# A change to a kernel

A Trainium2 kernel in raw Bass. Each change is traced through the code before it is run; then its result is given, and at the end why.

## The inputs

From the reference program:

~~~python
D_MODEL = 1024
BATCH = 1
SEQ = 256
DEPTH = 1
CHUNK = 64
D_RNN = 1024
RNN_BLOCKS = 16
RNN_BLOCK_DIM = D_RNN // RNN_BLOCKS
CONV_WIDTH = 4
LRU_C = 8.0
N_HEADS = 16
N_KV_HEADS = 4
HEAD_DIM = 64
D_ATTN = N_HEADS * HEAD_DIM
D_KV = N_KV_HEADS * HEAD_DIM
IDX_HEADS = 8
IDX_DIM = 64
TOPK_MAX = 256
D_FF = 4 * D_MODEL
N_BRANCHES = 2
EPS = 1e-6
SPLITS = (D_RNN, D_RNN, D_ATTN, D_KV, D_KV, IDX_HEADS * IDX_DIM, IDX_DIM, IDX_HEADS, N_BRANCHES * D_MODEL)
D_IN = D_RNN + D_RNN + D_ATTN + D_KV + D_KV + IDX_HEADS * IDX_DIM + IDX_DIM + IDX_HEADS + N_BRANCHES * D_MODEL
ATTN_HEADS = 4
QK_DIM = 64
V_DIM = 2 * QK_DIM
ATTN_WIDTH = ATTN_HEADS * V_DIM
ROPE_DIM = QK_DIM // 4
ROPE_THETA = 500000.0
Q_BLOCK = 128
HYENA_WIDTH = D_MODEL // 2
HYENA_ORDER = 2
FILTER_BANDS = 16
FILTER_EMB = 2 * FILTER_BANDS + 1
FILTER_HIDDEN = 64
DECAY_TARGET = 1e-2
FAST_DECAY_PCT = 0.3
SLOW_DECAY_PCT = 1.5
Q_COLS = ATTN_HEADS * 2 * QK_DIM
K_COLS = ATTN_HEADS * 2 * QK_DIM
def setup_inputs(seed=0):
    out = dict(first_inputs(seed))
    for name, value in second_inputs(seed + 1).items():
        if name != "x":
            out[name + "_2"] = value
    return out
def setup_inputs(seed=0):
    import zlib
    import numpy as np
    out = dict(_drawn_inputs(seed))
    spreads = {}
    factors = {'norm1_w': 2.788,
     'rg_ba': 8.0,
     'rg_bx': 8.0,
     'q_norm_w': 8.0,
     'k_norm_w': 8.0,
     'idx_k_norm_w': 3.891,
     'gate_b': 8.0,
     'norm2_w': 2.713,
     'norm1_g_2': 6.416,
     'short_conv_b_2': 8.0,
     'q_norm_g_2': 35.842,
     'k_norm_g_2': 42.098,
     'lambda_q1_2': 64.0,
     'lambda_k1_2': 32.542,
     'lambda_q2_2': 6.429,
     'lambda_k2_2': 200.0,
     'subln_g_2': 58.568,
     'filt_w1_2': 3.664,
     'filt_b1_2': 8.0,
     'filt_w2_2': 3.409,
     'filt_b2_2': 8.0,
     'filt_w3_2': 3.402,
     'filt_b3_2': 8.0,
     'filt_w_out_2': 3.257,
     'filt_freq_2': 8.0,
     'norm2_g_2': 23.841}
    for name, (base, spread) in spreads.items():
        noise = np.random.default_rng([zlib.crc32(name.encode()), seed]).standard_normal(out[name].shape)
        drawn = base * np.exp(spread * noise) if base else spread * noise
        out[name] = __import__('jax').numpy.asarray(drawn.astype(out[name].dtype))
    for name, factor in factors.items():
        out[name] = (out[name] * factor).astype(out[name].dtype)
    return out
~~~

## The kernel

This version passes the check below. Parts that the changes do not touch are left out, as marked.

~~~python
import math
from contextlib import ExitStack
import numpy as np
import concourse.bass as bass
from concourse import mybir
F32 = mybir.dt.float32
F32R = mybir.dt.float32r
ALU = mybir.AluOpType
ACT = mybir.ActivationFunctionType
AX = mybir.AxisListType
P = 128
T = 256
TT = T // P
D = 1024
KD = D // P
# ... lines 16 to 27 left out
UNIT = 4096
RING = 2
PIECE = 4
PIECES = 4
UNIT_PIECES = UNIT // (PIECE * P)
# ... lines 33 to 97 left out
def two_layers(nc, I, table, cols, out):
    with ExitStack() as ctx:
        sems = {}
        def S(name):
            if name not in sems:
                sems[name] = ctx.enter_context(nc.semaphore(name.replace(" ", "_")))
            return sems[name]
# ... lines 105 to 111 left out
        xT, hT = xh[:, 0:KD, :], xh[:, KD:2 * KD, :]
        with nc.sbuf_tensor("parts", [P, 8192], F32R) as parts:
            pass
        parts_room = sb("parts_room", [P, 8192])
        h_part = [parts[:, i * KD * T:(i + 1) * KD * T].rearrange("p (k t) -> p k t", k=KD) for i in range(2)]
        w_part = [parts[:, 4096 + i * 2048:6144 + i * 2048].rearrange("p (b k c) -> p b k c", b=PIECES, k=PIECE)
# ... lines 118 to 252 left out
        L2 = len(units)
# ... lines 254 to 258 left out
        MOE = len(units)
        MOE_UNITS = 3 * KD
        decay_end = cols["decay"][0] + cols["decay"][1]
        moe_room = [cst[:, decay_end - UNIT:decay_end], ring[:, (L2 + 10) % RING, :], ring[:, (L2 + 11) % RING, :],
                    area(19968, UNIT), xh.rearrange("p k t -> p (k t)"), parts_room[:, 0:UNIT],
                    parts_room[:, UNIT:2 * UNIT], area(0, UNIT)]
        MOE_RING = len(moe_room)
        loaded = [S(f"ring slot {s} loaded") for s in range(RING)]
        last_loaded = {L2 + 12 + i: S(f"last unit {i} loaded") for i in range(2)}
        moe_loaded = [S(f"expert ring slot {s} loaded") for s in range(MOE_RING)]
        def moe_slot(u):
            return moe_room[u % MOE_RING].rearrange("p (e c) -> p e c", e=GROUP)
        def slot_view(n, k):
            room = parts_room[:, (n - L2 - 12) * UNIT:(n - L2 - 11) * UNIT] if n in last_loaded else ring[:, n % RING, :]
            return room.rearrange("p (k c) -> p k c", k=k)
# ... lines 274 to 279 stand in the diff
            return ap.rearrange("(r c) -> r c", c=P)
        vec_loads = []
        for name, key in (("norm1", "norm1_w"), ("conv_b", "conv_b"), ("ba", "rg_ba"), ("bx", "rg_bx"), ("lam", "rg_lambda"),
                          ("norm2", "norm2_w"), ("norm1_2", "norm1_g_2"), ("norm2_2", "norm2_g_2"),
                          ("sconv_b", "short_conv_b_2")):
            vec_loads.append((name, rows(I[key][0])))
        for name, key in (("conv_w", "conv_w"), ("gate_b", "gate_b"), ("sconv_w", "short_conv_w_2")):
            vec_loads.append((name, I[key][0].rearrange("j (r c) -> (j r) c", c=P)))
        for name, key in (("qn", "q_norm_w"), ("kn", "k_norm_w"), ("ikn", "idx_k_norm_w"), ("qn2", "q_norm_g_2"),
                          ("kn2", "k_norm_g_2"), ("fb1", "filt_b1_2"), ("fb2", "filt_b2_2"), ("fb3", "filt_b3_2"),
                          ("freq", "filt_freq_2")):
            vec_loads.append((name, I[key]))
        vec_loads.append(("subln", I["subln_g_2"]))
        vec_loads = ([v for v in vec_loads if VEC[v[0]] < ROWS_A], [v for v in vec_loads if VEC[v[0]] >= ROWS_A])
        block = ctx.enter_context(nc.Block())
        use = [0] * 8
        bank_of, dense_at, used_at = {}, {}, {}
        seq = {"bank": 0, "dense": 0}
        def done(job):
            return S(dense_at[job][0]), dense_at[job][1]
        split_halves = [(n, h) for n in range(6, 12) for h in range(2)]
        LATE = len(split_halves)
        split_halves += [(n, h) for n in (14, 15, 16, 17) for h in range(2)]
        HALF_PIECES = 2 * KD // PIECE
        first_piece = {nh: HALF_PIECES * s for s, nh in enumerate(split_halves)}
# ... lines 305 to 311 stand in the diff
        def _(pe):
            def take(b, job):
                if use[b]:
                    pe.wait_ge(emptied[b], use[b])
                use[b] += 1
                bank_of[job] = (b, use[b])
                return bank[b]
            def wait_taken(job):
                b, n = bank_of[job]
                pe.wait_ge(emptied[b], n)
            def mm(o, l, r, first=True, last=True):
                return nc.tensor.matmul(o, lhsT=l, rhs=r, start=first, stop=last)
            def slot_ready(n):
                if n in last_loaded:
                    pe.wait_ge(last_loaded[n], 16)
                    return
                pe.wait_ge(loaded[n % RING], 16 * (n // RING + 1))
            def dense_bank(job):
                b = seq["bank"] % 4
                seq["bank"] += 1
                return take(b, job)
            def dense_done(ins, job):
                seq["dense"] += 1
                dense_at[job] = ("dense", seq["dense"])
                used_at[job[0]] = ("dense", seq["dense"])
                ins.then_inc(S("dense"), 1)
            def dense(n, h, src, nk=8):
                if h == 0:
                    slot_ready(n)
                w = slot_view(n, nk)
                ps = dense_bank((n, h))
                for t in range(2):
                    for k in range(nk):
                        c = (2 * h + t) * P
                        last = mm(ps[:, t * T:t * T + T], w[:, k, c:c + P], src[:, k, :], k == 0, k == nk - 1)
                dense_done(last, (n, h))
            def dense_split(n, h, h_set):
                ps = dense_bank((n, h))
                for t in range(2):
                    for q in range(KD // PIECE):
                        p = first_piece[(n, h)] + 2 * t + q
                        pe.wait_ge(S("pieces split"), p + 1)
                        for k in range(PIECE):
                            kk = PIECE * q + k
                            if t == 0:
                                pe.wait_ge(S("h split"), KD * h_set + kk + 1)
                            for m, (a, b) in enumerate(((0, 0), (0, 1), (1, 0))):
                                last = mm(ps[:, t * T:t * T + T], w_part[a][:, p % PIECES, k, :], h_part[b][:, kk, :],
# ... lines 360 to 365 stand in the diff
                ps = bank[bank_of[(n, h)][0]]
                o = ps[:, t * T:t * T + hi - lo] if hi - lo == T else ps[:, :]
                for k in range(KD):
                    last = mm(o, src[:, k, t * P:t * P + P], w[:, k, lo:hi], k == 0, k == KD - 1)
                return last
            def norm_stats(n):
                ps = take(5, ("stats", n))
                for k in range(KD):
                    pe.wait_ge(S("squares"), n * KD + k + 1)
                    last = mm(ps[:, 0:T], mean_d, hT[:, k, :], k == 0, k == KD - 1)
                last.then_inc(S("norm stats"), 1)
            def head_stats(i, n=512):
                ps = take(7, ("heads", i))
                pe.wait_ge(S("head squares"), i + 1)
                mm(ps[:, 0:n], mean_64, sqr[:, i % 2, 0:n]).then_inc(S("head stats"), 1)
            pe.wait_ge(S("tables loaded"), 16)
            pe.wait_ge(S("x loaded"), 16)
            for b in range(4):
                ps = take(4 + b, ("x", b))
                for k in (2 * b, 2 * b + 1):
                    for t in range(TT):
# ... lines 387 to 398 left out
            def filter_layer(l):
# ... lines 400 to 406 left out
                mm(ps[0:64, 0:T], w, src).then_inc(S("filter layer"), 1)
            norm_stats(0)
            pe.wait_ge(S("normed"), KD)
            dense(0, 0, hT)
            turn_vectors(1, ROWS_B)
            filter_layer(0)
            dense_bank((0, 1))
            for t in range(TT):
                last = token_major(0, 1, t, hT, 256, 512)
            dense_done(last, (0, 1))
            pe.wait_ge(S("indexer weights loaded"), 16)
            ps = take(4, "ik")
            for h in range(2):
                for k in range(KD):
                    last = mm(ps[64 * h:64 * h + 64, 0:T], ikiw[:, k, 0:64], hT[:, k, :], k == 0, k == KD - 1)
            last.then_inc(S("ik"), 1)
            ps = take(5, "iw")
            for t in range(TT):
                for k in range(KD):
                    last = mm(ps[:, 8 * t:8 * t + 8], hT[:, k, t * P:t * P + P], ikiw[:, k, 64:72], k == 0, k == KD - 1)
# ... lines 427 to 429 left out
            dense(1, 0, hT)
            head_stats(1, T)
            dense(1, 1, hT)
            filter_layer(2)
            def index_scores(a):
# ... lines 435 to 440 left out
                mm(ps[:, 0:2 * keys], iqT[:, t, q * P:q * P + P], ikpad[:, :, 0:keys]).then_inc(S("index scores"), 1)
            dense(2, 0, hT)
            for a in range(4):
                index_scores(a)
            dense(2, 1, hT)
# ... lines 446 to 448 left out
            dense(3, 0, hT)
            head_stats(3)
            dense(3, 1, hT)
            head_stats(4)
            dense(4, 0, hT)
            head_stats(5)
            dense(4, 1, hT)
            dense(5, 0, hT)
            dense(5, 1, hT)
            def att_scores(a):
# ... lines 459 to 462 left out
                for i in range(2):
                    ps = take(4 + i, ("att", a, i))
                    mm(ps[:, 0:2 * keys], qT[:, 2 * g + i, q * P:q * P + P], kpad[:, g, :, 0:keys])\
# ... lines 466 to 473 left out
            def att_out(a):
# ... lines 475 to 479 left out
                for h in range(2):
                    for kt in range(q + 1):
                        last = mm(ps[64 * h:64 * h + 64, 0:T], vtok[:, kt, g * 64:g * 64 + 64],
# ... lines 483 to 485 left out
            for a in range(8):
                att_scores(a)
                dense_split(*halves.pop(0), 0)
                att_turn(a)
                if a % 2:
                    dense_split(*halves.pop(0), 0)
                att_out(a)
            for k in range(KD):
# ... lines 494 to 497 left out
                mm(ps[:, 0:T], wa[:, k, :], xc[:, k, :])
                mm(ps[:, T:2 * T], wx[:, k, :], xc[:, k, :]).then_inc(S("rg"), 1)
            for a in range(8):
                wait_taken(("out", a))
            for n in (12, 13):
                for h in range(2):
                    dense(n, h, yatt)
            def filters(o):
                for jt in range(2):
                    for d in range(2):
                        ps = take(4 + 2 * jt + d, ("filter out", o, jt, d))
                        c = o * 1024 + d * 512
                        mm(ps[:, :], hid3[0:64, jt * P:jt * P + P], fwo[0:64, c:c + 512]).then_inc(S("filter out"), 1)
            def spectrum(o):
                pe.wait_ge(S("filter halves"), 2 * (o + 1))
                for m in range(5):
                    ps = take((4, 6, 7)[m % 3], ("spec", o, m))
                    src = fdif if m in (2, 3) else fsum
                    for jt in range(2):
                        if m < 4:
                            last = mm(ps[:, :], fwd[:, jt, m * P:m * P + P], src[:, o, jt, :], jt == 0, jt == 1)
                        else:
                            last = mm(ps[0:1, :], fwd[:, jt, T:T + 1], src[:, o, jt, :], jt == 0, jt == 1)
# ... lines 521 to 524 left out
            dense_split(14, 0, 1)
            dense_split(14, 1, 1)
            filters(1)
            dense_split(15, 0, 1)
            dense_split(15, 1, 1)
            pe.wait_ge(S("late tables loaded"), 16)
            spectrum(0)
            dense_split(16, 0, 2)
            dense_split(16, 1, 2)
            spectrum(1)
            dense_split(17, 0, 2)
            dense_split(17, 1, 2)
            norm_stats(1)
            ub = at["ff in"] = list(use)
            with pe.Fori(0, 4, 1) as i:
                for j in range(4):
                    pe.wait_ge(emptied[j], i + ub[j])
                    for t in range(2):
                        for q in range(KD // PIECE):
                            p = 4 * j + 2 * t + q
                            pe.wait_ge(S("pieces split"), i * 16 + (FF_PIECES + p + 1))
                            for k in range(PIECE):
                                kk = PIECE * q + k
                                if p < 2:
                                    pe.wait_ge(S("h split"), 3 * KD + kk + 1)
                                for m, (a, b) in enumerate(((0, 0), (0, 1), (1, 0))):
                                    last = mm(bank[j][:, t * T:t * T + T], w_part[a][:, p % PIECES, k, :], h_part[b][:, kk, :],
                                              kk == 0 and m == 0, kk == KD - 1 and m == 2)
                            last.then_inc(S("pieces used"), 1)
# ... lines 554 to 556 left out
            with pe.Fori(0, 4, 1) as i:
                for c in range(2):
                    pe.wait_ge(emptied[c], i + ub[c])
                    for q in range(UNIT_PIECES):
                        p = UNIT_PIECES * c + q
                        pe.wait_ge(S("pieces split"), i * 16 + (FF_PIECES + FF_IN_PIECES + p + 1))
                        pe.wait_ge(S("hidden split"), 2 * (q + 1))
                        for k in range(PIECE):
                            kk = PIECE * q + k
                            for m, (a, b) in enumerate(((0, 0), (0, 1), (1, 0))):
                                last = mm(bank[c][:, 0:T], w_part[a][:, p % PIECES, k, :], f_part[b][:, kk, :],
                                          kk == 0 and m == 0, kk == 31 and m == 2)
                        last.then_inc(S("pieces used"), 1)
            for b in range(2):
                use[b] += 4
            norm_stats(2)
# ... lines 573 to 579 stand in the diff
                mm(ps[:, :], C("perm"), rot).then_inc(S("rotated"), 1)
            def turn_hy(w):
                pe.wait_ge(S("short conv"), 4 * w + 4)
                for t in range(TT):
                    ps = take(4 + t, ("hy turn", w, t))
                    for k in range(4):
                        last = nc.tensor.transpose(ps[:, k * P:k * P + P], hyc[:, 4 * w + k, t * P:t * P + P], ident)
                    last.then_inc(S("hy turned"), 1)
            def to_freq(o, banks):
                for t in range(TT):
                    if o == 0:
                        wait_taken(("hy turn", 0, t))
                    else:
                        wait_taken(("hy time", 0, t))
                for m in range(2):
                    for part in range(2):
                        ps = take(banks[m][part], ("freq", o, m, part))
                        for t in range(TT):
                            c = part * T + m * P
                            last = mm(ps[:, :], fwd[:, t, c:c + P], ztok[:, t, :], t == 0, t == 1)
                        last.then_inc(S("freq"), 1)
            def to_time(o, banks):
                pe.wait_ge(S("products"), 2 * (o + 1))
                for t in range(2):
                    ps = take(banks[t], ("hy time", o, t))
                    if o == 0:
                        for m in range(4):
                            last = mm(ps[:, :], inv[:, m, t * P:t * P + P], ya[:, m, :], m == 0, m == 3)
                    else:
                        for c in range(2):
                            for m in range(4):
# ... lines 611 to 636 stand in the diff
                pe.wait_ge(S("heads roped"), 4)
                ps = take(4, ("att2", a))
                mm(ps[:, :], q2[:, h, q * P:q * P + P], kpad2[:, h, :, :]).then_inc(S("att2 scores"), 1)
            def att2_turn(a):
                pe.wait_ge(S("probs2"), a + 1)
                ps = take(5, ("turn2", a))
                for kt in range(TT):
                    last = nc.tensor.transpose(ps[:, kt * P:kt * P + P], prob2[:, 0, kt * P:kt * P + P], ident)
                last.then_inc(S("probs2 turned"), 1)
            def att2_out(h):
                wait_taken(("turn2", 2 * h + 1))
                for t in range(TT):
                    wait_taken((L2 + 5, t))
                ps = dense_bank(("out2", h))
                for kt in range(TT):
                    last = mm(ps[:, 0:T], v2[:, kt, h * P:h * P + P], aT[:, kt, :], kt == 0, kt == 1)
                last.then_inc(S("att2 out"), 1)
            def sub_stats(h):
                pe.wait_ge(S("out2 squares"), h + 1)
                ps = dense_bank(("sub", h))
                mm(ps[:, 0:T], mean_128, sqr[:, 0, 0:T]).then_inc(S("sub stats"), 1)
            halves = [(n, h) for n in range(L2 + 6, L2 + 10) for h in range(2)]
            for a in range(8):
                att2_scores(a)
                dense_split(*halves[a], 4)
# ... lines 662 to 671 left out
            for h in range(4):
                dense(L2 + 10, h, hyo, 4)
            for h in range(4):
                wait_taken(("out2", h))
            for h in range(4):
                dense(L2 + 11, h, att, 4)
            for t in range(TT):
# ... lines 679 to 691 left out
            def logits(t):
                for i in range(2):
                    wait_taken(("un", t, i))
                for k in range(KD):
                    last = mm(bank[4][:, t * EXPERTS:(t + 1) * EXPERTS], h2T[:, k, t * P:t * P + P], router[:, k, :],
                              k == 0, k == KD - 1)
                return last
            slot_ready(L2 + 12)
            slot_ready(L2 + 13)
            for t in range(TT):
                for n in (L2 + 12, L2 + 13):
                    if (t, n) == (1, L2 + 13):
                        turn_un(0)
                    dense_bank((n, t))
                    dense_done(token_major(n, t, t, merged2, 0, 512), (n, t))
# ... lines 707 to 714 left out
            for t in range(TT):
# ... lines 716 to 719 left out
            for t in range(TT):
# ... lines 721 to 723 left out
            def gather(g):
                for b in (6, 7):
# ... lines 726 to 730 left out
                    for k in range(4):
                        for t in range(TT):
                            kk = 4 * (b - 6) + k
                            last = mm(bank[b][:, k * P:k * P + P], un[:, t, kk * P:kk * P + P], pick[:, t, at_g],
# ... lines 735 to 739 left out
            for g in range(GROUPS):
                ps = take(4 + g % 2, ("spread", g))
                for t in range(TT):
# ... lines 743 to 745 left out
            base = seq["dense"]
            at["moe"] = (base, ug)
            with pe.Fori(0, GROUPS, 1) as g:
# ... lines 749 to 754 left out
                for k in range(KD):
                    for m in range(2):
                        w = moe_slot(2 * k + m)
                        unit_ready(2 * k + m)
                        for h in range(2):
                            for e in range(GROUP):
                                last = mm(bank[2 * m + h][CAP * e:CAP * e + CAP, :], xg[:, k, CAP * e:CAP * e + CAP],
                                          w[:, e, 512 * h:512 * h + 512], k == 0, k == KD - 1)
                            last.then_inc(S("dense"), 1)
# ... lines 764 to 773 left out
                for k in range(KD):
                    w = moe_slot(2 * KD + k)
                    unit_ready(2 * KD + k)
                    for h in range(2):
                        for e in range(GROUP):
                            last = mm(bank[4 + h][CAP * e:CAP * e + CAP, :], hhT[:, k, CAP * e:CAP * e + CAP],
                                      w[:, e, 512 * h:512 * h + 512], k == 0, k == KD - 1)
                        last.then_inc(S("dense"), 1)
                pe.wait_ge(S("spread copied"), g + 1)
                for h in range(2):
                    pe.wait_ge(emptied[4 + h], g * 2 + (ug[4 + h] + 2))
                    for t in range(TT):
                        b = 2 * h + t
                        pe.wait_ge(emptied[b], g * 2 + (ug[b] + 1))
                        mm(bank[b][:, :], spread[:, t * P:t * P + P], eo[:, 512 * h:512 * h + 512])\
# ... lines 789 to 797 left out
        def _(sp):
# ... lines 799 to 806 left out
            def slot_used(n):
                if FF_IN <= n < L2:
                    return "pieces split", FF_PIECES + UNIT_PIECES * (n - FF_IN + 1)
                return used_at[n]
            for n in range(MOE):
                if n >= RING:
                    counter, count = dense_at[(L2 + 9, 1)] if n in last_loaded else slot_used(n - RING)
                    sp.wait_ge(S(counter), count)
                sp.dma_start(slot_view(n, units[n].shape[1]), units[n])\
# ... lines 816 to 822 left out
                if n == 3:
# ... lines 824 to 826 left out
                    for v, key in enumerate(("lambda_q1_2", "lambda_k1_2", "lambda_q2_2", "lambda_k2_2")):
# ... lines 828 to 830 left out
            free = [("hy time", 4),
                    used_at[L2 + 10], used_at[L2 + 11],
                    ("merged2", 4),
                    ("x2 turned", 4),
                    used_at[L2 + 12], used_at[L2 + 13],
                    used_at[L2 + 13]]
            with sp.Fori(0, GROUPS, 1) as g:
                for u in range(MOE_UNITS):
# ... lines 839 to 842 left out
                    sp.wait_ge(S("dense"), g * (2 * MOE_UNITS) + (base + 2 * (u - MOE_RING) + 2))
                    sp.dma_start(moe_slot(u), src).then_inc(moe_loaded[u % MOE_RING], 16)
            for h in range(2):
                for t in range(TT):
# ... lines 847 to 852 left out
        def _(act):
# ... lines 854 to 871 left out
            def squares(n, ahead=None):
                for k in range(KD):
# ... lines 874 to 881 left out
                    A(hT[:, k, :], xT[:, k, :], ACT.Square).then_inc(S("squares"), 1)
# ... lines 883 to 922 left out
            def round_piece(i, p, first, start):
                n = first + p // UNIT_PIECES
                if p % UNIT_PIECES == 0 or (isinstance(i, int) and p % HALF_PIECES == 0):
                    act.wait_ge(loaded[n % RING], i * 16 + 16 * (n // RING + 1))
                if start + p >= PIECES:
                    act.wait_ge(S("pieces used"), i * 16 + (start + p - PIECES + 1))
                A(w_part[0][:, p % PIECES], piece_of(n, p), ACT.Copy).then_inc(S("pieces rounded"), 1)
            def round_half(s):
                n, h = split_halves[s]
                for p in range(HALF_PIECES * h, HALF_PIECES * (h + 1)):
                    round_piece(0, p, n, first_piece[(n, 0)])
            def round_next(pieces, first, start):
                for p in range(pieces):
                    round_piece(0, p, first, start)
            def round_h(src, counter, counts):
                for k in range(KD):
                    act.wait_ge(S(counter), counts[k])
                    A(h_part[0][:, k, :], src[:, k, :], ACT.Copy).then_inc(S("h rounded"), 1)
# ... lines 941 to 955 left out
            round_h(hT, "normed", [k + 1 for k in range(KD)])
# ... lines 957 to 984 left out
            round_half(0)
            half(5, 1)
            halves = [(n, h) for n in range(6, 12) for h in range(2)]
            ahead = iter(range(1, LATE))
            for a in range(8):
# ... lines 990 to 995 left out
                round_half(next(ahead))
# ... lines 997 to 1001 left out
                if a % 2:
                    if a < 7:
                        round_half(next(ahead))
# ... lines 1005 to 1041 left out
            round_half(LATE + 0)
            round_h(gate, "y rnn", [1 + k // 4 for k in range(KD)])
            for s in range(1, 5):
                round_half(LATE + s)
            round_h(merged, "merged", [1 + k // 2 for k in range(KD)])
            take_spectrum(0)
            round_half(LATE + 5)
            round_half(LATE + 6)
            take_spectrum(1)
            round_half(LATE + 7)
            squares(1, lambda: round_next(PIECES, FF_IN, FF_PIECES))
            root_of(("stats", 1), T, "norm stats", 2)
            round_h(hT, "normed", [KD + k + 1 for k in range(KD)])
            act.wait_ge(S("lambda dots"), 2)
            A(lam[:, 2:4], lam[:, 0:2], ACT.Exp).then_inc(S("lambda exp"), 1)
            def ff_bank(i, j, to):
                for p in range(4 * j + PIECES, min(4 * j + 4 + PIECES, to)):
                    round_piece(i, p, FF_IN, FF_PIECES)
                if to == 16 and j == 3:
                    round_next(PIECES, FF_OUT, FF_PIECES + FF_IN_PIECES)
                act.wait_ge(S("pieces used"), i * 16 + (FF_PIECES + 4 * j + 4))
# ... lines 1063 to 1071 left out
            with act.Fori(0, 3, 1) as i:
                for p in range(PIECES, PIECES + 16):
                    round_piece(i, p, FF_OUT, FF_PIECES + FF_IN_PIECES)
            for p in range(PIECES, 16):
                round_piece(3, p, FF_OUT, FF_PIECES + FF_IN_PIECES)
            squares(2, lambda: round_half(LATE + 8))
            root_of(("stats", 2), T, "norm stats", 3)
            round_h(hT, "normed", [2 * KD + k + 1 for k in range(KD)])
            def hy_half(j):
                n, h = L2 + j // 2, j % 2
                act.wait_ge(*done((n, h)))
                act.wait_ge(S("pads set again"), 2)
                empty(A(hyraw[:, 2 * j:2 * j + 2, 1:T + 1], pair(ps((n, h))[:, :]), ACT.Copy), (n, h))
                wait_taken((n, h))
                for k in (2 * j, 2 * j + 1):
                    A(hyc[:, k, :], hyraw[:, k, 0:T], ACT.Identity, scale=V("sconv_w", k), bias=V("sconv_b", k))\
                        .then_inc(S("short tap"), 1)
            def qk_half(i):
                n, h = L2 + 3 + i // 2, i % 2
                act.wait_ge(*done((n, h)))
# ... lines 1092 to 1114 stand in the diff
                for m in range(2):
                    ins = A(prob2[:, m, :], ps(("att2", a))[:, m * T:m * T + T], ACT.Exp, bias=nmx[:, m:m + 1],
                            scale=SC1, accum_out=rsum[:, m:m + 1])
# ... lines 1118 to 1124 stand in the diff
                act.wait_ge(S("probs2 turned"), a + 1)
                if q == 0 and h:
                    act.wait_ge(S("att2 out"), h)
                empty(A(aT[:, :, q * P:q * P + P], pair(ps(("turn2", a))[:, 0:T]), ACT.Copy), ("turn2", a))
                if q:
                    act.wait_ge(S("att2 out"), h + 1)
                    act.wait_ge(S("head stats"), 10)
                    if h:
                        act.wait_ge(S("sub stats"), h)
                    A(sqr[:, 0, 0:T], ps(("out2", h))[:, 0:T], ACT.Square).then_inc(S("out2 squares"), 1)
                    root_of(("sub", h), T, "sub stats", h + 1)
            for n, gates in ((L2 + 8, gates_h), (L2 + 6, gates_d)):
                for j in range(4):
                    wait_taken((n + j // 2, j % 2))
                A(gates, gates, ACT.Sigmoid).then_inc(S("gates opened"), 1)
            for t in range(TT):
                for n in range(2):
                    wait_taken((L2 + 12 + n, t))
# ... lines 1143 to 1149 left out
            for t in range(TT):
# ... lines 1151 to 1165 left out
            with act.Fori(0, GROUPS, 1) as g:
                act.wait_ge(S("dense"), g * (2 * MOE_UNITS) + (base + 4 * KD))
# ... lines 1168 to 1173 left out
                act.wait_ge(S("dense"), g * (2 * MOE_UNITS) + (base + 2 * MOE_UNITS))
# ... lines 1175 to 1177 left out
        def _(dve):
# ... lines 1179 to 1220 left out
            def norm(n, name):
                invert(T, ("stats", n))
                for k in range(KD):
                    X.scalar_tensor_tensor(hT[:, k, :], xT[:, k, :], V(name, k), rstd[:, 0:T], ALU.mult, ALU.mult)\
                        .then_inc(S("normed"), 1)
# ... lines 1226 to 1241 left out
            def rest_of_piece(i, p, first, start):
                n = first + p // UNIT_PIECES
                dve.wait_ge(S("pieces rounded"), i * 16 + (start + p + 1))
                X.tensor_tensor(w_part[1][:, p % PIECES], piece_of(n, p), w_part[0][:, p % PIECES].bitcast(F32),
                                ALU.subtract).then_inc(S("pieces split"), 1)
            def rest_of_half(s):
                n, h = split_halves[s]
                for p in range(HALF_PIECES * h, HALF_PIECES * (h + 1)):
                    rest_of_piece(0, p, n, first_piece[(n, 0)])
            def rest_of_next(pieces, first, start):
                for p in range(pieces):
                    rest_of_piece(0, p, first, start)
            def rest_of_h(src, h_set, k):
                dve.wait_ge(S("h rounded"), KD * h_set + k + 1)
                X.tensor_tensor(h_part[1][:, k, :], src[:, k, :], h_part[0][:, k, :].bitcast(F32), ALU.subtract)\
                    .then_inc(S("h split"), 1)
# ... lines 1258 to 1270 left out
            for h in range(2):
                sl = slice(64 * h, 64 * h + 64)
                ins = X.scalar_tensor_tensor(ikpad[sl, h, :], ps("ik")[sl, 0:T], V("ikn")[sl], rstd[sl, 0:T],
# ... lines 1274 to 1276 left out
            for k in range(KD):
                rest_of_h(hT, 0, k)
            def index_sum(a):
# ... lines 1280 to 1282 left out
                for i in range(2):
                    w = iw[:, 8 * q + 2 * t + i:8 * q + 2 * t + i + 1]
                    src = far if t == 0 and i == 0 else score
                    ins = X.scalar_tensor_tensor(score[:, q, 0:keys], relu[:, a % 2, i * keys:(i + 1) * keys], w,
# ... lines 1287 to 1317 left out
            rest_of_half(0)
            ahead = iter(range(1, LATE))
            for a in range(8):
# ... lines 1321 to 1339 left out
                rest_of_half(next(ahead))
                if q:
# ... lines 1342 to 1344 left out
                    if a < 7:
                        rest_of_half(next(ahead))
# ... lines 1347 to 1349 left out
                for j in range(1, 4):
                    ins = X.scalar_tensor_tensor(xc[:, a, :], rnn[:, a, 1 + j:1 + j + T], V("conv_w", 8 * j + a),
# ... lines 1352 to 1355 left out
            def split_norm(n, name, h_set):
                invert(T, ("stats", n))
                for k in range(KD + 1):
                    if k < KD:
                        X.scalar_tensor_tensor(hT[:, k, :], xT[:, k, :], V(name, k), rstd[:, 0:T], ALU.mult, ALU.mult)\
                            .then_inc(S("normed"), 1)
                    if k:
                        rest_of_h(hT, h_set, k - 1)
# ... lines 1364 to 1404 left out
            rest_of_half(LATE + 0)
# ... lines 1406 to 1409 left out
            for j in range(4):
                filter_window(j // 2, j % 2)
                rest_of_half(LATE + j + 1)
# ... lines 1413 to 1422 left out
            for j in range(4):
                if j < 3:
                    rest_of_half(LATE + 5 + j)
                else:
                    rest_of_next(PIECES, FF_IN, FF_PIECES)
# ... lines 1428 to 1437 left out
            def ff_bank(i, j, to):
                for p in range(4 * j + PIECES, min(4 * j + 4 + PIECES, to)):
                    rest_of_piece(i, p, FF_IN, FF_PIECES)
                if to == 16 and j == 3:
                    rest_of_next(PIECES, FF_OUT, FF_PIECES + FF_IN_PIECES)
# ... lines 1443 to 1447 left out
                X.tensor_tensor(f_part[1][:, bass.ds(i * 8 + 2 * j, 2), :], pair(fsq[:, j % 2, :]),
                                f_part[0][:, bass.ds(i * 8 + 2 * j, 2), :].bitcast(F32), ALU.subtract)\
                    .then_inc(S("hidden split"), 1)
# ... lines 1451 to 1455 left out
            def ff_out_tile(i, c, to):
                for p in range(8 * c + PIECES, min(8 * c + 8 + PIECES, to)):
                    rest_of_piece(i, p, FF_OUT, FF_PIECES + FF_IN_PIECES)
                if to == 16 and c == 1:
                    rest_of_half(LATE + 8)
                dve.wait_ge(S("pieces used"), i * 16 + (FF_PIECES + FF_IN_PIECES + 8 * c + 8))
                xk = xT[:, bass.ds(i * 2 + c, 1), :]
                X.tensor_tensor(xk, bank[c][:, 0:T].unsqueeze(1), xk, ALU.add).then_inc(emptied[c], 1)
            with dve.Fori(0, 3, 1) as i:
                for c in range(2):
                    ff_out_tile(i, c, 32)
            for c in range(2):
                ff_out_tile(3, c, 16)
            split_norm(2, "norm1_2", 4)
            dve.wait_ge(S("lambda exp"), 2)
            link(X.tensor_tensor(lam[:, 4:5], lam[:, 3:4], lam[:, 2:3], ALU.subtract))
# ... lines 1472 to 1478 stand in the diff
                                            ALU.mult, ALU.add))
                X.scalar_tensor_tensor(hyc[:, k, :], hyraw[:, k, 2:T + 2], V("sconv_w", 24 + k), hyc[:, k, :],
                                       ALU.mult, ALU.add).then_inc(S("short conv"), 1)
            def head_norm(i):
                n, h = L2 + 3 + i // 2, i % 2
                invert(512, ("heads", 6 + i))
                X.scalar_tensor_tensor(rot, ps((n, h))[:, :], V("qn2" if i < 2 else "kn2"), rstd[:, :],
                                       ALU.mult, ALU.mult).then_inc(emptied[bank_of[(n, h)][0]], 1)
                wait_taken((n, h))
                link(X.tensor_tensor(pair(rot2), pair(rot), C("cos").unsqueeze(1).broadcast_to([P, 2, T]), ALU.mult))
            def finish_rope(i):
                dve.wait_ge(S("rotated"), i + 1)
                empty(X.tensor_tensor(pair(rot), pair(ps(("rope", i))[:, :]), C("sin").unsqueeze(1).broadcast_to([P, 2, T]),
                                      ALU.mult), ("rope", i))
                wait_taken(("rope", i))
                if i < 2:
                    X.tensor_tensor(q2[:, 2 * i:2 * i + 2, :], pair(rot), pair(rot2), ALU.add).then_inc(S("heads roped"), 1)
                else:
                    for side in range(2):
                        sl = slice(64 * side, 64 * side + 64)
                        ins = X.tensor_tensor(kpad2[sl, 2 * (i - 2):2 * (i - 2) + 2, side, :], pair(rot[sl]), pair(rot2[sl]),
# ... lines 1500 to 1502 left out
            def multiply(o):
                for m in range(2):
                    zc, zs = ps(("freq", o, m, 0)), ps(("freq", o, m, 1))
                    pc, pz = spec[:, o, m, :], spec[:, o, 2 + m, :]
                    dve.wait_ge(S("freq"), 4 * o + 2 * m + 2)
                    X.tensor_tensor(ya[:, m, :], zc[:, :], pc, ALU.mult)
                    empty(X.tensor_tensor(ya[:, 2 + m, :], zc[:, :], pz, ALU.mult), ("freq", o, m, 0))
                    X.tensor_tensor(cross[:, 0, :], zs[:, :], pz, ALU.mult)
                    empty(X.tensor_tensor(cross[:, 1, :], zs[:, :], pc, ALU.mult), ("freq", o, m, 1))
                    wait_taken(("freq", o, m, 0))
                    wait_taken(("freq", o, m, 1))
                    minus = row0[:, 1:2] if m == 0 else -1.0
                    link(X.scalar_tensor_tensor(ya[:, m, :], cross[:, 0, :], minus, ya[:, m, :], ALU.mult, ALU.add))
                    link(X.tensor_tensor(ya[:, 2 + m, :], ya[:, 2 + m, :], cross[:, 1, :], ALU.add))
                    if m == 0:
                        X.tensor_copy(ya[0:1, 2, :], cross[0:1, 0, :]).then_inc(S("products"), 1)
# ... lines 1519 to 1537 stand in the diff
                empty(X.tensor_tensor(ztok[:, t, :], ps(("hy time", 0, t))[:, :], g1tok[:, t, :], ALU.mult), ("hy time", 0, t))
            def normalise2(a):
                h, q = a // 2, a % 2
                dve.wait_ge(S("att2 scores"), a + 1)
                link(X.tensor_reduce(mx[:, 0:2], pair(ps(("att2", a))[:, :]), AX.X, ALU.max))
                X.tensor_scalar(nmx[:, 0:2], mx[:, 0:2], -SC1, None, ALU.mult).then_inc(S("maxima2"), 1)
                wait_taken(("att2", a))
                link(X.reciprocal(rsum[:, 0:2], rsum[:, 0:2]))
                link(X.tensor_tensor(rsum[:, 1:2], rsum[:, 1:2], lam[:, 4:5], ALU.mult))
# ... lines 1547 to 1560 stand in the diff
                    for t in range(2):
                        dve.wait_ge(S("hy time"), 3 + t)
                        empty(X.tensor_tensor(hyo[:, 2 * t:2 * t + 2, :], pair(ps(("hy time", 1, t))[:, :]),
                                              hyo[:, 2 * t:2 * t + 2, :], ALU.mult), ("hy time", 1, t))
                if q:
                    invert(T, ("sub", h))
                    empty(X.scalar_tensor_tensor(att[:, h, :], ps(("out2", h))[:, 0:T], lam[:, 5:6], rstd[:, 0:T],
                                                 ALU.mult, ALU.mult), ("out2", h))
            dve.wait_ge(S("gates opened"), 1)
            for h in range(4):
                n = L2 + 10
                dve.wait_ge(*done((n, h)))
                empty(X.tensor_tensor(merged2[:, 2 * h:2 * h + 2, :], pair(ps((n, h))[:, :]), gates_h[:, 2 * h:2 * h + 2, :],
                                      ALU.mult), (n, h))
            dve.wait_ge(S("gates opened"), 2)
            for h in range(4):
                n = L2 + 11
# ... lines 1578 to 1583 left out
            for t in range(TT):
# ... lines 1585 to 1587 left out
            def add_mixers(t, n):
                dve.wait_ge(*done((L2 + 12 + n, t)))
                wait_taken(("x2", t, n))
                xx = x2[:, t, 512 * n:512 * n + 512]
                empty(X.tensor_tensor(xx, ps((L2 + 12 + n, t))[:, :], xx, ALU.add), (L2 + 12 + n, t))
# ... lines 1593 to 1615 left out
            for t in range(TT):
# ... lines 1617 to 1635 left out
            for t in range(TT):
# ... lines 1637 to 1639 left out
            for t in range(TT):
# ... lines 1641 to 1652 left out
            with dve.Fori(0, GROUPS, 1) as g:
# ... lines 1654 to 1661 left out
                dve.wait_ge(S("dense"), g * (2 * MOE_UNITS) + (base + 2 * MOE_UNITS))
                X.tensor_copy(eo[:, 512:1024], bank[5][:, :]).then_inc(emptied[5], 1)
                for h in range(2):
                    for t in range(TT):
# ... lines 1666 to 1670 left out
        def _(pool):
# ... lines 1672 to 1689 left out
            pool.wait_ge(S("pieces used"), L2_PIECES)
# ... lines 1691 to 1711 left out
~~~

## The check

Each version is built for the chip and then run in the instruction-level simulator with its race detector on. The run must end, and the outputs must be finite and agree with the reference within bounds. A version can fail by a data race, a semaphore race, a deadlock, NaN or inf, wrong values, a read of memory that it has not written, or a refusal by the build. The simulator fills memory that was never written with NaN and refuses most reads of bytes that still belong to an earlier tile. The race detector takes semaphore waits and drains, with what follows from them, as order. Queue order serves between TensorE's matmuls and transposes, except in the row-tile case below; on another engine it does not order a compute instruction's write after an earlier compute instruction's read, whatever the distance. It also counts as data races, when nothing orders them, two engines on one PSUM bank and 32-partition quadrant, reads included; two matmuls from different row tiles of one tiling mode into one bank and quadrant; and two Pool instructions in which different Q7 cores both read or both write the same 16 partitions, the cores being counted from each operand's start partition. A wait on an engine's compute instruction covers its earlier compute instructions. Most reads of SBUF or PSUM bytes last written under another tensor's name are refused, padding included.

## Change 1, to the kernel above

~~~diff
--- before.py
+++ after.py
@@ -274,6 +274,8 @@
         def piece_of(n, p):
             if FF_OUT <= n < L2:
                 return slot_view(n, 32)[:, PIECE * (p % UNIT_PIECES):PIECE * (p % UNIT_PIECES) + PIECE, :]
+            if n == L2 + 5:
+                return slot_view(n, 8)[:, p % UNIT_PIECES, :].rearrange("p (k c) -> p k c", c=P)
             t, q = (p % UNIT_PIECES) // 2, p % 2
             return slot_view(n, 8)[:, PIECE * q:PIECE * q + PIECE, t * P:t * P + P]
         def rows(ap):
@@ -305,7 +307,7 @@
         FF_PIECES = HALF_PIECES * len(split_halves)
         FF_IN_PIECES = 8 * UNIT_PIECES
         L2_PIECES = FF_PIECES + 2 * FF_IN_PIECES
-        for s, nh in enumerate([(L2 + n, h) for n in (0, 1, 2, 6, 7, 8, 9) for h in range(2)]):
+        for s, nh in enumerate([(L2 + n, h) for n in range(10) for h in range(2)]):
             first_piece[nh] = L2_PIECES + HALF_PIECES * s
             split_halves.append(nh)
         @block.tensor
@@ -360,6 +362,23 @@
                                           kk == 0 and m == 0, kk == KD - 1 and m == 2)
                         last.then_inc(S("pieces used"), 1)
                 dense_at[(n, h)] = ("pieces used", p + 1)
+                used_at[n] = ("pieces split", p + 1)
+            def token_split(n, h_set, between):
+                pss = [dense_bank((n, t)) for t in range(TT)]
+                for k in range(KD):
+                    p = first_piece[(n, 0)] + k
+                    pe.wait_ge(S("pieces split"), p + 1)
+                    pe.wait_ge(S("h split"), KD * h_set + k + 1)
+                    for t in range(TT):
+                        for m, (a, b) in enumerate(((0, 0), (0, 1), (1, 0))):
+                            last = mm(pss[t][:, :], h_part[a][:, k, t * P:t * P + P],
+                                      w_part[b][:, p % PIECES].rearrange("p k c -> p (k c)"),
+                                      k == 0 and m == 0, k == KD - 1 and m == 2)
+                    last.then_inc(S("pieces used"), 1)
+                    if k == 3:
+                        between()
+                for t in range(TT):
+                    dense_at[(n, t)] = ("pieces used", p + 1)
                 used_at[n] = ("pieces split", p + 1)
             def token_major(n, h, t, src, lo, hi):
                 w = slot_view(n, 8)
@@ -573,7 +592,6 @@
             for n in range(L2, L2 + 3):
                 for h in range(2):
                     dense_split(n, h, 4)
-            pe.wait_ge(S("normed"), 3 * KD)
             def rope(i):
                 wait_taken((L2 + 3 + i // 2, i % 2))
                 ps = take(7, ("rope", i))
@@ -611,26 +629,21 @@
                                 cc = (2 * t + c) * P
                                 last = mm(ps[:, c * T:c * T + T], ya[:, m, cc:cc + P], inv[:, m, :], m == 0, m == 3)
                     last.then_inc(S("hy time"), 1)
-            dense(L2 + 3, 0, hT)
+            dense_split(L2 + 3, 0, 4)
             head_stats(6)
             turn_hy(0)
-            dense(L2 + 3, 1, hT)
+            dense_split(L2 + 3, 1, 4)
             rope(0)
             head_stats(7)
             turn_hy(1)
-            dense(L2 + 4, 0, hT)
+            dense_split(L2 + 4, 0, 4)
             rope(1)
             head_stats(8)
             to_freq(0, ((4, 5), (4, 5)))
-            dense(L2 + 4, 1, hT)
+            dense_split(L2 + 4, 1, 4)
             rope(2)
             head_stats(9)
-            slot_ready(L2 + 5)
-            for t in range(TT):
-                dense_bank((L2 + 5, t))
-                dense_done(token_major(L2 + 5, t, t, hT, 0, 512), (L2 + 5, t))
-                if t == 0:
-                    rope(3)
+            token_split(L2 + 5, 4, lambda: rope(3))
             to_time(0, (5, 6))
             def att2_scores(a):
                 h, q = a // 2, a % 2
@@ -1092,23 +1105,27 @@
                 head_square(6 + i, ps((n, h))[:, :])
                 root_of(("heads", 6 + i), 512, "head stats", 7 + i)
             for j in range(6):
-                if j < 5:
-                    round_half(LATE + 9 + j)
+                round_half(LATE + 9 + j)
                 hy_half(j)
+            round_half(LATE + 15)
             qk_half(0)
             for t in range(TT):
                 act.wait_ge(S("hy turned"), t + 1)
                 empty(A(ztok[:, t, :], ps(("hy turn", 0, t))[:, :], ACT.Copy), ("hy turn", 0, t))
+            round_half(LATE + 16)
             qk_half(1)
             for t in range(TT):
                 act.wait_ge(S("hy turned"), 2 + t + 1)
                 empty(A(g1tok[:, t, :], ps(("hy turn", 1, t))[:, :], ACT.Copy), ("hy turn", 1, t))
+            round_half(LATE + 17)
             qk_half(2)
+            round_half(LATE + 18)
             qk_half(3)
+            round_half(LATE + 19)
+            round_half(LATE + 20)
             for t in range(TT):
                 act.wait_ge(*done((L2 + 5, t)))
                 empty(A(v2[:, t, :], ps((L2 + 5, t))[:, :], ACT.Copy), (L2 + 5, t))
-            round_half(LATE + 14)
             for a in range(8):
                 h, q = a // 2, a % 2
                 act.wait_ge(S("maxima2"), a + 1)
@@ -1118,7 +1135,7 @@
                 empty(ins, ("att2", a))
                 n, hh_ = L2 + 6 + a // 2, a % 2
                 if a < 7:
-                    round_half(LATE + 15 + a)
+                    round_half(LATE + 21 + a)
                 act.wait_ge(*done((n, hh_)))
                 dst = (gates_d if a < 4 else gates_h)[:, 2 * (a % 4):2 * (a % 4) + 2, :]
                 empty(A(dst, pair(ps((n, hh_))[:, :]), ACT.Copy), (n, hh_))
@@ -1472,7 +1489,7 @@
             link(X.tensor_scalar(lam[:, 4:5], lam[:, 4:5], -0.2, None, ALU.add))
             link(X.tensor_scalar(lam[:, 5:6], V("subln"), 0.8, None, ALU.mult))
             for k in range(12):
-                if k % 2 == 0 and k < 10:
+                if k % 2 == 0:
                     rest_of_half(LATE + 9 + k // 2)
                 dve.wait_ge(S("short tap"), k + 1)
                 link(X.scalar_tensor_tensor(hyc[:, k, :], hyraw[:, k, 1:T + 1], V("sconv_w", 12 + k), hyc[:, k, :],
@@ -1519,19 +1536,25 @@
                     else:
                         X.tensor_copy(cross[:, 1, 0:8], cross[:, 0, 0:8]).then_inc(S("products"), 1)
                     dve.wait_ge(S("products"), 2 * o + m + 1)
+            rest_of_half(LATE + 15)
             head_norm(0)
             dve.wait_ge(S("pads set again"), 2)
+            rest_of_half(LATE + 16)
             finish_rope(0)
             head_norm(1)
+            rest_of_half(LATE + 17)
             finish_rope(1)
             head_norm(2)
             for o in range(2):
                 for m in range(5):
                     wait_taken(("spec", o, m))
             multiply(0)
+            rest_of_half(LATE + 18)
             finish_rope(2)
             head_norm(3)
+            rest_of_half(LATE + 19)
             finish_rope(3)
+            rest_of_half(LATE + 20)
             for t in range(TT):
                 dve.wait_ge(S("hy time"), t + 1)
                 wait_taken(("hy turn", 1, t))
@@ -1547,14 +1570,13 @@
                 link(X.tensor_scalar(prob2[:, 1, :], prob2[:, 1, :], rsum[:, 1:2], None, ALU.mult))
                 X.scalar_tensor_tensor(prob2[:, 0, :], prob2[:, 0, :], rsum[:, 0:1], prob2[:, 1, :], ALU.mult, ALU.add)\
                     .then_inc(S("probs2"), 1)
-            rest_of_half(LATE + 14)
             for a in range(8):
                 h, q = a // 2, a % 2
                 if a:
                     dve.wait_ge(S("probs2 turned"), a)
                 normalise2(a)
                 if a < 7:
-                    rest_of_half(LATE + 15 + a)
+                    rest_of_half(LATE + 21 + a)
                 if a == 1:
                     multiply(1)
                 if a == 3:
~~~

### Trace

1. The hunks in order.
 - `piece_of`: unit L2+5 gets pieces of one k row by 512 columns.
 - `split_halves`: the list grows from 14 to 20 halves of L2 (n = 0..9), which moves `first_piece` and `L2_PIECES`-relative numbers.
 - `dense_split` context, plus new `token_split`: two dense banks, `h_part` as the stationary operand and `w_part` as the moving one.
 - PE removes `pe.wait_ge(S("normed"), 3 * KD)`.
 - PE: L2+3 and L2+4 use `dense_split`, and L2+5 uses `token_split`.
 - ACT: `round_half(LATE + 9..20)`, then `LATE + 21 + a`.
 - DVE: `rest_of_half(LATE + 9..20)`, then `LATE + 21 + a`.

2. Piece numbering. `split_halves` begins with 12 entries (LATE = 12), then 8, so FF_PIECES = 4*20 = 80. FF_IN_PIECES = 8*8 = 64 and L2_PIECES = 208. The new list gives s = 0..19, so (L2+n, h) starts at 208 + 4*(2n+h). Index in `split_halves` is 20 + 2n + h = LATE + 8 + 2n + h. Thus LATE+8 is (L2,0), LATE+13 is (L2+2,1), LATE+14 is (L2+3,0), LATE+18 is (L2+5,0), LATE+19 is (L2+5,1), LATE+20 is (L2+6,0), and LATE+27 is (L2+9,1). The last call is 21+6 = 27, so the whole list is covered.

3. Call counts. ACT: LATE+8 in `squares(2, ...)`, then 9..14 in the j loop, 15, 16, 17, 18, 19, 20, then 21..27. DVE: `rest_of_half(LATE + 8)` in `ff_out_tile`, 9..14 at k = 0,2,..,10, 15..20, 21..27. Both are in numerical order, each half once. PE consumes L2..L2+2 (halves 8..13), L2+3 (14,15), L2+4 (16,17), L2+5 (18,19), L2+6..9 (20..27). The order is the same.

4. Does `round_half` for h = 1 select the right pieces? It runs p in 4..7 with `first_piece[(n, 0)]` as start, so p of L2+5 goes 0..7, k = p % 8. `round_piece` waits for `loaded` at p % 8 == 0 or p % HALF_PIECES == 0. `w_part[0][:, p % PIECES]` uses local p; `token_split` uses global p % 4, and 208 + 40 = 248 is divisible by 4. They agree.

5. Shapes. `slot_view(n, 8)[:, k, :]` is [P, 512], rearranged to (k c) with c=128, giving [P, 4, 128]. `w_part[0][:, p % 4]` is [P, 4, 128]. The `n == L2 + 5` test uses a Python int n: for `round_half` n is a unit number. In the FF loops n is FF_IN or FF_OUT plus p//8. FF_OUT's pieces reach p = PIECES+15 = 19, so n = FF_OUT+2, which stays below L2 with eight units; no accidental match. The 512 columns suit L2+5, whose earlier use was `token_major(..., 0, 512)`. Moving operand `w_part[b][:, s].rearrange("p k c -> p (k c)")`: the slot in `w_part` is laid b, k, c, and "k c" is contiguous, 512 wide. Legal, one bank.

6. Maths. The products are (h hi, w hi), (h hi, w lo), (h lo, w hi); `h_part[a]` is stationary [128 k-rows, 128 tokens] and output is tokens by 512. Start flag at k=0,m=0 clears the bank; each t has its own bank, so the interleaving does not clear the other's bits. Both operands are F32R by the same tensor. F32R matmul with 512 moving columns fits one bank.

7. `h_part` content: set 4 is `split_norm(2, "norm1_2", 4)`, h split up to 40. Who overwrites it afterwards? `dense_split(..., 4)` for L2+6..9 still used it in the passing code, so nothing reuses it before. The room `parts_room` reuse by units L2+12 waits `dense_at[(L2 + 9, 1)]` = ("pieces used", 288): last p+1 = 208+4*19+3+1 = 288. Its write covers `parts_room[:, 0:8192]`, all readers done by then? Readers are PE up to piece 288 (last), and ACT and DVE writes of pieces 288 precede them. DVE's `rest_of_piece` reads `w_part[0]` and completes before "pieces split" 288, which the last matmul waits on.

8. Slots: which counters free them? `used_at[n] = ("pieces split", p + 1)`. For L2+3 it becomes 208+4*7+4 = 240, and for L2+4 it is 248, L2+5 it is 256. Sync loads unit n after slot_used(n-2). Is the slot fully read at "pieces split" 256? ACT reads each piece for the rounded part first, DVE waits on "pieces rounded", so DVE's last increment covers both. DVE and ACT read the slot only there; PE no longer reads it directly. ✓. `slot_used` for n between FF_IN and L2 is unchanged. `moe_room` uses `ring[(L2+10)%RING]`, unaffected. Does any reader of "dense" counts hold hard numbers? `used_at[L2 + 10]` and `base = seq["dense"]` are both computed, so fewer "dense" increments shift them together. The left-out region lines 1063–1071 use computed names as far as printed.

9. pool waits `pool.wait_ge(S("pieces used"), L2_PIECES)`: 208, unchanged. Here the wait can be passed only by monotone increments.

10. Removed `pe.wait_ge(S("normed"), 3 * KD)`. Which PE reads depended on it? `dense(L2+3..)` read hT; those are gone. `h split` 40 implies DVE's rest_of_h after normed. Does something later overwrite hT with an order that ran through PE's reads? The old PE reads of hT are gone; remaining readers are ACT `round_h(hT)` and DVE. A later writer into hT's bytes (`xh` area, `moe_room` slot 4, or others) waits on PE progress; "h split" 40 orders ACT and DVE reads before PE's pieces used, so a PE-derived wait still covers them. DVE's own hT write is ordered before via `normed` → ACT → `h rounded` → DVE.

11. Dense-bank turn and PE order. Old L2+5: bank t=0, then t=1 with rope(3) between. New: both banks are taken first, rope(3) after k=3. Dense bank sequence: L2 uses six halves, L2+3 two, L2+4 two, L2+5 two; the same count and order, banks unchanged. Let banks be b0.. from L2,0: (L2,0)=0,(L2,1)=1,(L2+1,0)=2,(L2+1,1)=3,(L2+2,0)=0,(L2+2,1)=1,(L2+3,0)=2,(L2+3,1)=3,(L2+4,0)=0,(L2+4,1)=1,(L2+5,0)=2,(L2+5,1)=3 relative. Taking bank 3 needs (L2+3,1) emptied, by head_norm(1), which is done before. `emptied` 2 and 3 must not wait on rope(3).

12. Deadlock walk, with four piece buffers. ACT order: half 9..14 each before hy_half(j). Is ACT's `round_half(LATE + 9 + j)` blocked? Half s needs "pieces used" of half s-1, i.e. PE finished half s-1. ACT: round 14 = (L2+3,0) requires PE to finish half 13 = (L2+2,1), needing bank 1: emptied (L2+0,1)? relative bank 1 was used by (L2,1), emptied by hy_half(1), before. Half 14 written, then hy_half(5) waits done(L2+2,1). DVE must split half 13 first: k=8 → 13; at k=8 it comes after short tap 8, from hy_half(3). ACT before hy_half(4) does round 13; fine. DVE at k=10 does 14, needing rounded by ACT at j=5: before hy_half(5). fine.

13. ACT `round_half(15)` then `qk_half(0)`. Half 15 needs PE done half 14 (L2+3,0). PE does dense_split(L2+3,0) with DVE k=10 split 14; bank 2 previously (L2+1,0), emptied by hy_half(2). ok. Then PE `head_stats(6)` waits "head squares" 7 from ACT qk_half(0), after round 15. Good, no cycle. PE then `turn_hy(0)`: needs short conv 4, DVE done; takes banks 4, 5. DVE: after k loop, `rest_of_half(15)` needs rounded 15 by ACT, before qk_half(0). Then head_norm(0) invert needs ACT root from head stats: fine.

14. PE `dense_split(L2+3, 1)` needs split 15, done by DVE. Bank 3 emptied by hy_half(3). ACT then turns ztok, needs hy turned 2; then round 16 needs PE used 15: PE's turn_hy(0) precedes, dense_split 15 next. Its splits are available. Fine. DVE after head_norm(0): `rest_of_half(16)` before `finish_rope(0)`. It needs ACT round 16, needing PE to finish half 15, which comes before `rope(0)` on PE. ACT path to round 16: qk_half(0), two ztok copies. qk_half(0)'s root needs head stats 7: PE. Fine. PE rope(0) waits taken (L2+3,0), by head_norm(0) and perhaps ACT; done.

15. PE: head_stats(7): needs qk_half(1) on ACT, after round 16. OK. `take(7)` needs bank 7 emptied by finish_rope(0) after rope(0); DVE does it after rest 16. PE then turn_hy(1): takes 4, 5, emptied by ztok copies. short conv 8 ready. ACT in qk_half(1) waits head stats 8: PE in `head_stats(7)`, needing DVE finish_rope(0). DVE waits rest 16 (ready) → fine. Then ACT g1tok waits hy turned 4. PE turn_hy(1) next. Then PE dense_split(L2+4,0) half 16: split done; bank 0 was (L2+2,0), emptied by hy_half(4). ACT round 17 needs used 16: fine. DVE: head_norm(1), rest 17 (needs ACT round 17, needs PE half 16, which comes before rope(1)). PE's half 16 needs nothing from DVE beyond split 16. OK. DVE finish_rope(1) needs rope(1), PE after half 16, waits taken (L2+3,1) by head_norm(1). Good.

16. PE head_stats(8): ACT qk_half(2) after round 17. Done(L2+4,0) ready. DVE head_norm(2) then multiply(0) needs PE to_freq(0): `wait_taken(("hy turn",0,t))` done by ACT, and takes 4,5 twice: first take after g1tok copies empty them (ACT, before round 17); second take emptied by multiply m=0. Then PE half 17 (L2+4,1): split 17 ready, bank 1 emptied by hy_half(5). ACT round 18 after qk_half(2) needs used 17: PE must pass to_freq(0), which needs DVE multiply(0) m=0; DVE reaches multiply(0) after head_norm(2), whose invert needs ACT qk_half(2)'s root. Fine. DVE multiply(0) then rest 18: needs ACT round 18, needs PE half 17. OK.

17. PE rope(2) waits taken (L2+4,0) by head_norm(2): done. head_stats(9): needs bank 7 emptied by finish_rope(2), DVE after rest 18, and ACT qk_half(3), after round 18. OK. ACT qk_half(3) waits done(L2+4,1), ready, then head stats 10. DVE: rest 18, finish_rope(2), head_norm(3), rest 19, finish_rope(3), rest 20. PE after head_stats(9): token_split: takes banks 2 and 3 (relative), emptied by head_norm(0)/(1). Pieces of half 18 (k=0..3) split; used. Then rope(3) waits taken (L2+4,1), i.e. head_norm(3): DVE reaches it before rest 19. Bank 7 is emptied by ACT, by qk_half(3)'s root of ("heads",9). ACT round 19 after qk_half(3): needs used of half 18: PE increments before rope(3). Good. PE k=4..7 need split 19: DVE rest 19, then finish_rope(3). ACT round 20 needs used of half 19: PE gets there after DVE rest 19. DVE finish_rope(3) needs rope(3): done before k=4. DVE rest 20 needs ACT round 20, needs PE half 19 used. Fine.

18. ACT then waits done(L2+5,0): ("pieces used", 256), copies v2. PE to_time(0, (5,6)) takes banks 5 and 6, waits products 2; DVE done. DVE waits hy time; no cycle. Attention loop: a=0 PE att2_scores(0), dense_split((L2+6,0)) half 20, ready; ACT `round_half(LATE+21)` after exp: same offsets as formerly 15 → (L2+6,1). Old LATE+14 was (L2+6,0), new LATE+20. Consistent.

19. Sync: loads. Unit L2+5 goes into the slot of L2+3, freed at split 240 = half 15. ACT round 18 comes later. L2+6 frees at split 248 (half 17), needed for half 20. Unit L2+8 needs slot of L2+6, split of half 21: unchanged. L2+7 waits split 256 (half 19), needed for half 22. No cycle with in-order sync. `loaded` wait in `round_piece`: 16*(n//2+1), exact per unit. Could a `loaded` wait be met by another unit's increments? Unit n+2 is only loaded after n's split, so no. However, the slot views change: PE formerly waited `slot_ready(L2+3)`; now only ACT waits, DVE through rounded.

20. Data race candidates on `w_part`. ACT writes w_part[0] buffer after "pieces used" start+p-3: for half 18, start = first_piece[(L2+5,0)] = 248−? Recomputing: 208+4*10 = 248, confirming step 4; used_at for L2+5 is 256, L2+4 is 248, L2+3 is 240. DVE writes w_part[1] after "pieces rounded", which itself follows used. The "pieces used" increment sits on the last matmul (t=1,m=2), covering earlier matmuls. The increments total 8 per unit in `token_split`, matching. `between()` at k==3 runs after the increment. The `pieces used` semaphore maximum is 288.

21. PSUM conflict between engines: v2 copies read banks after both t finish (256). `emptied` waits on take precede. ACT `empty(...,(L2+5,t))` increments once each. `att2_out` waits for them. In `token_split` `dense_at[(n,t)]` is set to the same count, and `done` is resolved on ACT's trace after PE's. `bank_of` keyed (n,t) matches `ps((L2+5,t))`.

22. Are there other readers of the old timings? Pool at L2 may reuse regions after "normed" or "dense" counts; lines 1691–1711 are left out and cannot be judged. Hidden: PE's `normed` wait could have ordered writes by PE-signalled engines over `xT`-related bytes. `hyo`, `kpad2`, `q2`, `v2` locations are left out. If v2 or q2 lay in hT, then ACT's v2 write would need DVE's and ACT's hT reads done, which "h split" 40 supplies through PE's first dense_split. hy_half's wait on `done` covers DVE's hT reads as well.

23. Precision: the split form is what every other projection uses; three terms instead of one rounding pass or an exact fp32 one. Dropping low by low loses far less than the tolerance already accepted for L2..L2+2. ACT rounds `hT` and weights to F32R by output dtype; L2+5 takes that same route.

24. Weighing. The riskiest new access is `token_split` with its four-buffer ring crossing `rope(3)`; it closes by PE's "pieces used" increments of half 18 coming before `rope(3)` and by `round_half(LATE + 19)` following `qk_half(3)`. Numbering, slot freeing and bank turns all agree. No printed line yields a fault, so the version is forecast to pass; the remainder of doubt lies in left-out lines that might count "dense".

Verdict before the run: it passes the check (chance of passing: 83 in 100).

### Result

The version passed the check. It also gave the right result on a Trainium2 chip.

## Why change 1 passed

A near version deadlocked:

~~~text
DeadlockException: Deadlock detected!
simulate(): machine quiescent with 35 timeline(s) still parked — deadlock:
  core 0 I-3104: parked on SemWait { wait: SyncWait { sync_type: semaphore, id: 104, ant_name: Some("bank4_emptied"), wait_mode: sem_ge_imm, wait_value: Some(31), wait_reg: None }, receive_overhead_ns: 29 }
  core 0 I-4523: parked on SemWait { wait: SyncWait { sync_type: semaphore, id: 143, ant_name: Some("pieces_split"), wait_mode: sem_ge_imm, wait_value: Some(256), wait_reg: None }, receive_overhead_ns: 0 }
[cut]
~~~

From that version to this one:

~~~diff
--- before.py
+++ after.py
@@ -1549,6 +1549,6 @@
                 for m in range(5):
                     wait_taken(("spec", o, m))
+            multiply(0)
             rest_of_half(LATE + 18)
-            multiply(0)
             finish_rope(2)
             head_norm(3)
~~~

The tightest place is DVE's order `multiply(0)` then `rest_of_half(LATE + 18)`. PE runs `to_freq(0, ((4, 5), (4, 5)))` before `dense_split(L2 + 4, 1, 4)`. Its m = 1 takes reuse banks 4 and 5, which only m = 0 of `multiply(0)` empties. `rest_of_half(LATE + 18)` waits on "pieces rounded". ACT rounds piece 248, the first of half 18, only after "pieces used" reaches 245, and PE makes that increment inside `dense_split(L2 + 4, 1, 4)`. With `multiply(0)` first the chain runs one way.

The near version had `rest_of_half(LATE + 18)` ahead of `multiply(0)`. DVE then waited for ACT, ACT for PE, and PE for DVE's emptying of bank 4. The message shows a wait on "bank4_emptied" >= 31, likely PE's second take in `to_freq(0)`, and one on "pieces_split" >= 256, which matches Sync waiting to load unit L2+7 (`used_at[L2 + 5]`). The second is a consequence: half 18 was never split. The message does not name engines. The rule comes from the code's waits: each engine's in-order queue stops at an unmet wait. The later crossing of `rest_of_half(LATE + 19)` and `rope(3)` also holds: `token_split` uses pieces 248 to 251 before calling `rope(3)`.

The trace in hindsight. The forecast was right. Step 16 decided it: PE must pass `to_freq(0)`, which needs m = 0 of `multiply(0)`, and DVE reaches that before "rest 18". This is the cycle the near version closes. Step 23 is false in "the split form is what every other projection uses": units 0 to 5, 12, 13 and L2+10 to L2+13 still go through plain `dense` or `token_major`. Step 24 ranked the `rope(3)` crossing first; it holds, but the near run shows a cycle at the `multiply(0)` crossing. Step 22 rested on left-out lines for where `v2`, `q2` and others lie; the simulator pass with the race detector settles that doubt there, and the chip run gave the right result.

To carry over. When a projection moves onto a shared ring of split pieces, check for each added split wait on DVE that every bank that DVE empties and PE must take before freeing the ring's previous pieces is emptied earlier in DVE's order.
